# A change to a kernel

A Trainium2 kernel in Tile for eight cores. Each change is traced through the code before it is run; then its result is given, and at the end why.

## The inputs

From the reference program:

~~~python
D_MODEL = 1024
BATCH = 1
SEQ = 1024
DEPTH = 1
D_MIX = D_MODEL
ATT_WIDTH = D_MIX // 2
SSD_WIDTH = D_MIX - ATT_WIDTH
HEAD_DIM = 64
N_Q_HEADS = ATT_WIDTH // HEAD_DIM
N_KV_HEADS = 2
Q_PER_KV = N_Q_HEADS // N_KV_HEADS
ROPE_AXIS_DIM = HEAD_DIM // 2
ROPE_THETA = 10000.0
Q_BLOCK = 128
GRID_W = 64
SSD_HEAD_DIM = 64
SSD_HEADS = SSD_WIDTH // SSD_HEAD_DIM
SSD_GROUPS = 2
HEADS_PER_GROUP = SSD_HEADS // SSD_GROUPS
D_STATE = 128
CONV_WIDTH = 5
CONV_CH = SSD_WIDTH + 2 * SSD_GROUPS * D_STATE
CHUNK = 128
N_DIRS = 2
D_FF = 2816
PLE_DIM = 256
N_NORMS = 4
ALPHA = (2.0 * DEPTH) ** 0.25
BETA = (8.0 * DEPTH) ** -0.25
SPLIT_SIZES = [N_Q_HEADS * HEAD_DIM, N_KV_HEADS * HEAD_DIM, N_KV_HEADS * HEAD_DIM,
               SSD_WIDTH, SSD_WIDTH, SSD_GROUPS * D_STATE, SSD_GROUPS * D_STATE,
               N_DIRS * SSD_HEADS]
IN_PROJ_WIDTH = sum(SPLIT_SIZES)
SPLIT_POINTS = [int(v) for v in np.cumsum(SPLIT_SIZES)[:-1]]
LN_EPS = 1e-5
RMS_EPS = 1e-6
~~~

The reference program's inputs, by name, type and shape, before any split over the cores:

~~~text
x: bfloat16 [1, 1024, 1024]
p: bfloat16 [1, 1, 1024, 256]
ln_g: bfloat16 [1, 4, 1024]
ln_b: bfloat16 [1, 4, 1024]
ffn1_w_in: bfloat16 [1, 1024, 5632]
ffn1_w_out: bfloat16 [1, 2816, 1024]
w_in: bfloat16 [1, 1024, 2320]
q_norm: bfloat16 [1, 64]
k_norm: bfloat16 [1, 64]
conv_w: bfloat16 [1, 5, 1024]
conv_b: bfloat16 [1, 1024]
dt_bias: bfloat16 [1, 2, 8]
a_log: bfloat16 [1, 2, 8]
d_skip: bfloat16 [1, 8]
ssd_norm: bfloat16 [1, 512]
w_out: bfloat16 [1, 1024, 1024]
ffn2_w_in: bfloat16 [1, 1024, 5632]
ffn2_w_out: bfloat16 [1, 2816, 1024]
ple_w: bfloat16 [1, 256, 1024]
ple_gate_w: bfloat16 [1, 1024, 1024]
ple_gate_b: bfloat16 [1, 1024]
~~~

## The kernel

This version passes the check below. Parts that the changes do not touch are left out, as marked.

~~~python
import numpy as np
import concourse.bass as bass
import concourse.tile as tile
from concourse import mybir
from concourse.libnrt import (
    PhysicalAddress,
    get_dma_mask_from_physical,
    logical_to_physical_core_id,
)
BF = mybir.dt.bfloat16
F32 = mybir.dt.float32
A = mybir.AluOpType
F = mybir.ActivationFunctionType
X = mybir.AxisListType.X
E = mybir.EngineType
ALPHA = 2.0 ** 0.25
LN_EPS = 1e-5
RMS_EPS = 1e-6
NW = 18
CS = 1.0 / ALPHA
def input_shard_spec():
    return {
        "x": (None, "core_a", None),
        "p": (None, None, ("core_a", "core_b", "hbm"), None),
        "ffn1_w_out": (None, ("core_b", "hbm"), None),
        "ffn2_w_out": (None, ("core_b", "hbm"), None),
    }
def rope_tables():
    inv = 10000.0 ** (-np.arange(0, 32, 2, dtype=np.float32) / np.float32(32))
    row = np.repeat(np.arange(16, dtype=np.float32), 64)
    col = np.tile(np.arange(64, dtype=np.float32), 16)
    ang = np.concatenate([row[:, None] * inv, col[:, None] * inv], axis=-1)
    return np.concatenate([np.cos(ang), np.sin(ang)], axis=-1).astype(np.float32)
def peer(arm, rank):
    lg = arm.logical - arm.logical % 8 + rank
    ph = logical_to_physical_core_id(lg % 128, arm.node_id_4, trn_type="TRN2")
    return PhysicalAddress.from_phys(ph), get_dma_mask_from_physical(arm.pa.phys, ph)
def bc(ap, n):
    return ap.unsqueeze(2).to_broadcast([ap.shape[0], ap.shape[1], n])
def bmid(ap, n):
    return ap.unsqueeze(1).to_broadcast([ap.shape[0], n, ap.shape[1]])
def kernel(tc, ins, outs):
    nc = tc.nc
    out = outs[0]
    ALL = [list(range(8))]
# ... lines 46 to 49 left out
    with ExitStack() as st:
# ... lines 51 to 55 left out
        def bank(dtype=F32, shape=None):
            if shape is None:
                shape = [128, 512] if dtype == F32 else [128, 1024]
            return pp.tile(shape, dtype, name="bank", tag="bank")
        rvb = [ap.tile([128, 1024], BF, name=f"rv{b}") for b in range(3)]
        rv = {1: rvb, 2: rvb}
        halo = ap.tile([128, 10, 32], BF, name="halo")
        kvr = ap.tile([128, 8, 260], BF, name="kvr")
        str1 = ap.tile([128, 8, 130], F32, name="str1")
        str2 = ap.tile([128, 8, 128], BF, name="str2")
        x2p = [ap.tile([128, 8, 128], BF, name=f"x2p{b}") for b in range(3)]
        st.enter_context(tc.manual_schedule())
        x_tok = ap.tile([128, 4, 1024], BF, name="x_tok", tag="big")
# ... lines 69 to 73 left out
        def load_x(b):
            (nc.scalar if b < 2 else nc.scalar).dma_start(out=x_tok[:, b, :], in_=xin[bass.ds(offs[b] * 128, 128), :])
        units = []
        def ffn_units(win, wout):
            w3 = win[0].rearrange("(k p) n -> p k n", p=128)
            w2 = wout[0]
            for i in range(2):
                for u in range(2):
                    units.append(("c", w3, u * 2816 + i * 256))
            units.append(("l", w3))
            for j in range(2):
                units.append(("r", w2[j * 256:(j + 1) * 256, :]))
            units.append(("h", w2))
        win3 = ins["w_in"][0].rearrange("(k p) n -> p k n", p=128)
        U = {}
# ... lines 89 to 105 left out
        wdt = cst.tile([128, 8, 16], BF, name="wdt")
        def load_next():
            i = len(loaded)
            if i >= len(units):
                return
            how = units[i]
            if how[0] == "l":
                t = wp.tile([128, 8, 384], BF, name=f"w{i}", tag="wl", bufs=2)
                for d0, c0, n in ((0, 512, 192), (256, 3328, 128), (192, 3456, 64)):
                    nc.sync.dma_start(out=t[:, :, d0:d0 + n], in_=how[1][:, :, bass.ds(qrt * 704 + c0, n)])
                loaded.append(t)
                return
            t = wp.tile([128, 2048], BF, name=f"w{i}", tag="w")
            a = 8 if how[0] in "cn" else 2
            v = t[:].rearrange("p (a b) -> p a b", a=a)
            if how[0] == "c":
                if i < 1:
                    for h in range(2):
                        nc.sync.dma_start(out=v[:, h * 4:h * 4 + 4, :], in_=how[1][:, h * 4:h * 4 + 4, bass.ds(qrt * 704 + how[2], 256)])
                else:
                    nc.sync.dma_start(out=v, in_=how[1][:, :, bass.ds(qrt * 704 + how[2], 256)])
            elif how[0] == "n":
                nc.sync.dma_start(out=v, in_=win3[:, :, how[1]:how[1] + 256])
            elif how[0] == "r":
                nc.sync.dma_start(out=v, in_=how[1].rearrange("(k p) n -> p k n", p=128))
            else:
                nc.sync.dma_start(out=v[:, 0, :], in_=how[1][512:640, :])
                nc.gpsimd.memset(v[0:64, 1, :], 0.0)
                nc.sync.dma_start(out=v[64:128, 1, :], in_=how[1][640:704, :])
            loaded.append(v)
            if i == U["kv"]:
                nc.sync.dma_start(out=wdt[:], in_=win3[:, :, 2304:2320])
        def w(key, off=0):
            return loaded[U[key] + off]
# ... lines 140 to 146 left out
        gscr = nc.dram_tensor("gscr", [8, 64], BF)
        gn = []
        gscr1 = nc.dram_tensor("gscr1", [4, 16], F32)
        def gate1(src):
            nc.sync.dma_start(out=gscr1[0:1, 0:4], in_=src)
        def gate(src):
            nc.sync.dma_start(out=gscr[len(gn):len(gn) + 1, 0:8], in_=src)
            gn.append(1)
        ident = cst.tile([128, 128], BF, name="ident")
        nc.gpsimd.memset(ident[:], 1.0)
        nc.gpsimd.affine_select(out=ident[:], in_=ident[:], pattern=[[-1, 128]], base=0,
                                channel_multiplier=1, compare_op=A.is_equal, fill=0.0)
        nc.gpsimd.memset(halo[:], 0.0)
        tri = cst.tile([128, 2, 128], BF, name="tri")
# ... lines 161 to 165 left out
        mneg = cst.tile([128, 2, 128], BF, name="mneg")
        nc.gpsimd.tensor_scalar(mneg[:], tri[:], -1.0, 30000.0, A.add, A.mult)
        onesb = cst.tile([128, 128], BF, name="onesb")
        nc.gpsimd.memset(onesb[:], 1.0)
        nhalf = cst.tile([128, 2], F32, name="nhalf")
        nc.gpsimd.memset(nhalf[:], -0.5)
        epst = cst.tile([128, 2], F32, name="epst")
        nc.gpsimd.memset(epst[:, 0:1], LN_EPS * CS * CS)
        nc.gpsimd.memset(epst[:, 1:2], RMS_EPS)
        ones1 = cst.tile([1, 128], BF, name="ones1")
        nc.gpsimd.memset(ones1[:], 1.0)
        pv = cst.tile([15, 1024], BF, name="pv")
# ... lines 178 to 185 left out
        def bcast_load(src, n, nm):
            t = cst.tile([128, n], BF, name=nm)
            nc.sync.dma_start(out=t[:], in_=src.to_broadcast([128, n]))
            return t
# ... lines 190 to 194 left out
        gb = cst.tile([1, 1024], BF, name="gb")
# ... lines 196 to 200 left out
        p_tok = cst.tile([128, 256], BF, name="p_tok")
        nc.sync.dma_start(out=p_tok[:], in_=ins["p"][0, 0])
        rtab = nc.inline_tensor(rope_tables(), name="rope_tab")
        cs = cst.tile([128, 2, 32], F32, name="cs")
        nc.sync.dma_start(out=cs[:], in_=rtab[bass.ds(pid_s * 128, 128), :].rearrange("p (t i) -> p t i", t=2))
        avec = cst.tile([128, 16], F32, name="avec")
        def mk_rope(nw, scale, nm):
            t = cst.tile([128, 4, 32], F32, name=nm)
            w2 = nw[:].rearrange("p (i t) -> p t i", t=2)
            for a, (c, w) in enumerate(((0, 0), (1, 1), (1, 0), (0, 1))):
                nc.vector.tensor_tensor(t[:, a, :], cs[:, c, :], w2[:, w, :], A.mult)
            if scale != 1.0:
                nc.vector.tensor_scalar(t[:], t[:], scale, None, A.mult)
            return t
        while len(loaded) < U["mix"]:
# ... lines 216 to 220 left out
        ) as cc:
            sm = cc.sems
            pid_p = nc.gpsimd.partition_id()
            def send(b, dst, src, sem):
                for arm in tc.SwitchCoreId([E.Pool], n=512):
                    pa, mask = peer(arm, (arm.logical % 8) ^ b)
                    cc.remote_dma(dst, src, remote_sem=sem, pid=pa.pnc, routing_id=pa.rid, dma_engine_mask=mask)
            ka = ap.tile([128, 2, 8, 128], BF, name="ka", tag="A")
            nc.gpsimd.memset(ka[64:128], 0.0)
            nc.gpsimd.memset(ka[64:66], 1.0)
            qaT = ap.tile([128, 8, 128], BF, name="qaT", tag="qaT")
            nc.gpsimd.memset(qaT[64:128], 0.0)
            AT = cst.tile([128, 2, 128], BF, name="AT")
            nc.gpsimd.memset(AT[:], 0.0)
            sel = cst.tile([128, 2, 16], BF, name="sel")
            nc.gpsimd.tensor_tensor(sel[:, 0, :], ident[:, 0:16], ident[:, 32:48], A.add)
            nc.gpsimd.tensor_scalar(sel[:, 1, :], sel[:, 0, :], -1.0, None, A.mult)
            kvs = ap.tile([128, 260], BF, name="kvs")
            nc.gpsimd.memset(kvs[:, 128:260], 1.0)
            wps = bank()
            for _ in range(36):
                nc.tensor.matmul(wps[:, 0:128], ident[:], ident[:], start=True, stop=True)
            xT = ap.tile([128, 8, 512], BF, name="xT", tag="B8")
            def mk_xT(b):
                for h in range(2):
                    ps = bank(BF)
                    for k in range(4):
                        nc.tensor.transpose(ps[:, k * 128:(k + 1) * 128], x_tok[:, b, (h * 4 + k) * 128:(h * 4 + k + 1) * 128], ident[:])
                    pv3 = ps[:, 0:512].rearrange("p (k t) -> p k t", k=4)
                    if h:
                        nc.scalar.activation(xT[:, 4:8, b * 128:(b + 1) * 128], pv3, F.Copy)
                    else:
                        nc.vector.tensor_copy(xT[:, 0:4, b * 128:(b + 1) * 128], pv3)
            pt_ps = bank(BF)
            def mk_ptv():
              for c in range(8):
                nc.tensor.transpose(pt_ps[:, c * 16:c * 16 + 15], pv[:, c * 128:(c + 1) * 128], ident[0:15, 0:15])
              nc.vector.tensor_copy(ptv[:], pt_ps[:, 0:128].rearrange("p (c r) -> p c r", r=16)[:, :, 0:15])
              nc.vector.tensor_scalar(nssT[:], ptv[:, 0:4, 14], 0.5 * CS, None, A.mult)
            ptv = cst.tile([128, 8, 15], F32, name="ptv")
            nssT = cst.tile([128, 4], F32, name="nssT")
            def gT(i, k):
                return ptv[:, k, 6 + i:7 + i]
            def bT(i, k):
                return ptv[:, k, 10 + i:11 + i]
            cdiag = ap.tile([128, 8, 5, 128], BF, name="cdiag", tag="big")
            def mk_cdiag(c):
                for t in range(5):
                    nc.vector.tensor_scalar(cdiag[:, c, t, :], ident[:], ptv[:, c, t:t + 1], None, A.mult)
            def h_fin(hT, j, G, Uu, up_psum_shift=False):
                sg = wk.tile([128, 512], BF, name="sg", tag="sg")
                if j < 5:
                    nc.scalar.activation(sg[:], G[:], F.Silu)
                    nc.vector.scalar_tensor_tensor(hT[:, j, :], sg[:], 0.5 * CS, Uu[:], A.mult, A.mult)
                else:
                    nc.scalar.activation(sg[64:128, :], G[0:64, :], F.Silu)
                    nc.vector.scalar_tensor_tensor(hT[64:128, 5, :], sg[64:128, :], 0.5 * CS, G[64:128, :], A.mult, A.mult)
            def h_lhs(key, j, u, k):
                if j < 4:
                    return w(key, 2 * (j // 2) + u)[:, k, j % 2 * 128:(j % 2 + 1) * 128]
                if j == 4:
                    return w(key, 4)[:, k, u * 256:u * 256 + 128]
                return w(key, 4)[:, k, 128:256]
            def h_mm(key, j, u, o, rhs):
                for k in range(8):
                    nc.tensor.matmul(o, h_lhs(key, j, u, k), rhs[:, k, :], start=(k == 0), stop=(k == 7))
            def ffn_out(key, hT, b, hf, last):
                ps = bank()
                c = slice(hf * 512, (hf + 1) * 512)
                t = slice(b * 128, (b + 1) * 128)
                for j in range(5):
                    nc.tensor.matmul(ps[:], hT[:, j, t], w(key, 5 + j // 2)[:, j % 2, c], start=(j == 0), stop=False)
                nc.tensor.matmul(ps[:], hT[:, 5, t], w(key, 7)[:, 1, c], start=False, stop=last)
                return ps
            def resid(ps, xk, hf, last=False):
                for kk in range(4):
                    nc.tensor.matmul(ps[:, kk * 128:(kk + 1) * 128], xk(hf * 4 + kk), ident[:], start=False, stop=last and kk == 3)
            def ffn_tail(key, hT, xk, rvs, sem0):
                for b in (3, 2, 1):
                    snd = wk.tile([128, 1024], BF, name="snd", tag="snd", bufs=2)
                    for hf in range(2):
                        po = ffn_out(key, hT, b, hf, True)
                        if hf:
                            nc.scalar.activation(snd[:, 512:1024], po[:], F.Copy)
                        else:
                            nc.vector.tensor_copy(snd[:, 0:512], po[:])
                    send(b, rvs[b - 1][:], snd[:], sm[sem0 + b - 1])
                own = []
# ... lines 309 to 314 left out
                for b in (3, 2, 1):
                    for hf in range(2):
                        nc.tensor.matmul(own[hf][:], ident[:], rvs[b - 1][:, hf * 512:(hf + 1) * 512], start=False, stop=(b == 1))
                return own
            def rsq(o, i, scale, e):
                nc.scalar.activation(o, i, F.Ln, bias=epst[:, e:e + 1], scale=scale)
                nc.scalar.activation(o, o, F.Exp, scale=-0.5)
            def rsp(o, i, m, e):
                nc.vector.tensor_scalar(o, i, m, e, A.mult, A.add)
                nc.gpsimd.tensor_tensor(o, o, nhalf[:, 0:o.shape[1]], A.pow)
            def ln_stats(zz, pool=False):
                stt = wk.tile([128, 2, 6], F32, name="stt")
                mv = wk.tile([128, 2], F32, name="mv")
                rs = wk.tile([128, 1], F32, name="rs")
                nb = wk.tile([128, 1], F32, name="nb")
# ... lines 330 to 332 left out
                if pool:
                    rsp(rs[:], mv[:, 1:2], 1.0, EPS)
                else:
                    rsq(rs[:], mv[:, 1:2], 1.0, 0)
                nc.vector.scalar_tensor_tensor(nb[:], mv[:, 0:1], -1.0, rs[:], A.mult, A.mult)
                return mv, rs, nb
            EPS = LN_EPS * CS * CS
            def ln_full(i, zz, xh, dst):
                warm(9)
                mv, rs, nb = ln_stats(zz)
                for c in range(2):
                    cc_ = slice(c * 256, c * 256 + 256)
                    nc.vector.tensor_scalar(xh[:, c * 256:c * 256 + 256], zz[0][:, cc_], mv[:, 0:1], rs[:], A.subtract, A.mult)
                    nc.scalar.activation(xh[:, 512 + c * 256:768 + c * 256], zz[1][:, cc_], F.Identity, bias=nb[:], scale=rs[:])
                srcs = {}
                for eng, ks in ((0, (0, 1)), (1, (4, 5)), (0, (2, 3)), (1, (6,)), (0, (7,))):
                    tb = bank(BF)
                    for a, k in enumerate(ks):
                        src = tb[:, a * 128:(a + 1) * 128]
                        nc.tensor.transpose(src, xh[:, k * 128:(k + 1) * 128], ident[:])
                        srcs[k] = src
                for eng, k in ((0, 0), (1, 4), (0, 1), (1, 5), (0, 2), (1, 6), (0, 3), (0, 7)):
                    if eng == 0:
                        nc.vector.tensor_scalar(dst(k), srcs[k], gT(i, k), bT(i, k), A.mult, A.add)
                    else:
                        nc.scalar.activation(dst(k), srcs[k], F.Identity, bias=bT(i, k), scale=gT(i, k))
            def warm(n):
                wb = bank()
                for _ in range(n):
                    nc.tensor.matmul(wb[:], ident[:], bmid(ident[:], 4), start=True, stop=True)
            nc.scalar.preload_act_table_set("silu_and_others")
            hT = ap.tile([128, 6, 512], BF, name="hT", tag="hT")
            nc.gpsimd.memset(hT[0:64, 5, :], 0.0)
            g0 = [(bank(), bank()) for j in range(2)]
            def g0mm(u, b):
                for j in range(2):
                    h_mm("f1", j, u, g0[j][u][:, b * 128:(b + 1) * 128], xT[:, :, b * 128:(b + 1) * 128])
# ... lines 370 to 384 left out
            for j in range(2, 6):
                G = bank()
                h_mm("f1", j, 0, G[:], xT)
                Uu = None
                if j < 5:
                    Uu = bank()
# ... lines 391 to 396 left out
            nc.scalar.preload_act_table_set("natural_log_exp_and_others")
            nc.scalar.activation(avec[:], alog[:], F.Exp)
            nc.vector.tensor_scalar(avec[:], avec[:], -1.0, None, A.mult)
            z = ffn_tail("f1", hT, lambda k: xT[:, k, 0:128], rv[1], 0)
            xh = ap.tile([128, 1024], BF, name="xh", tag="xh")
            x1e = ap.tile([128, 8, 192], BF, name="x1e")
            ln_full(0, [z[0][:], z[1][:]], xh, lambda k: x1e[:, k, 32:160])
            edge = ap.tile([128, 8, 4], BF, name="edge")
# ... lines 405 to 421 left out
            class Rope:
                def __init__(self, ps, nh, tab, nm):
                    self.nh, self.tab, self.nm = nh, tab, nm
                    self.ps = ps
                    self.sq = ap.tile([128, nh, 64], F32, name=f"sq{nm}", tag="xh" if nm == "q" else "sqk")
                    self.ss = wk.tile([128, nh], F32, name=f"ss{nm}")
                def norm(self):
                    nc.scalar.activation(self.sq[:], self.ps.rearrange("p (h d) -> p h d", d=64), F.Square)
                    nc.vector.tensor_reduce(self.ss[:], self.sq[:], X, A.add)
                    rsq(self.ss[:], self.ss[:], 1.0 / 64, 1)
                def rot1(self):
                    nh, nm = self.nh, self.nm
                    v = self.ps.rearrange("p (h i t) -> p t h i", t=2, i=32)
                    m = ap.tile([128, 4, nh, 32], F32, name=f"m{nm}", tag=f"m{nm}")
                    for a, s in enumerate((0, 1, 0, 1)):
                        nc.vector.tensor_tensor(m[:, a], v[:, s], bmid(self.tab[:, a, :], nh), A.mult)
                    self.m = m
                def rot2(self):
                    nh, nm, m = self.nh, self.nm, self.m
                    self.r = ap.tile([128, 2, nh, 32], F32, name=f"r{nm}", tag=f"r{nm}")
                    nc.vector.tensor_tensor(self.r[:, 0], m[:, 0], m[:, 1], A.subtract)
                    nc.vector.tensor_tensor(self.r[:, 1], m[:, 2], m[:, 3], A.add)
                def scale(self, eng, dst):
                    for t in range(2):
                        eng.tensor_tensor(dst[:, :, t * 32:(t + 1) * 32], self.r[:, t], bc(self.ss[:], 32), A.mult)
            krot = ap.tile([128, 2, 64], BF, name="krot")
            rk = Rope(psk[:, 0:128], 2, ktab, "k")
            dt = ap.tile([128, 16], F32, name="dt")
            dr = wk.tile([128, 16], F32, name="dr")
            da = wk.tile([128, 16], F32, name="da")
            rk.norm()
            nc.vector.tensor_tensor(dr[:], psd[:, 0:16], dtb[:], A.add)
            nc.vector.scalar_tensor_tensor(da[:], dr[:], -1.0, dr[:], A.mult, A.max)
            rk.rot1()
            rk.rot2()
            nc.scalar.activation(da[:], da[:], F.Exp, scale=-1.0)
            nc.scalar.activation(da[:], da[:], F.Ln, bias=1.0)
            rk.scale(nc.vector, krot[:])
            nc.scalar.activation(kvs[:, 128:260].rearrange("p (g e) -> p g e", g=2)[:, :, 0:64],
                                 psk[:, 128:256].rearrange("p (g d) -> p g d", g=2), F.Copy)
            pskt = bank(BF)
            nc.tensor.transpose(pskt[:, 0:128], krot[:].rearrange("p g d -> p (g d)"), ident[:])
            nc.vector.tensor_copy(kvs[:, 0:128], pskt[:, 0:128])
            inc = cc.remote_dma_broadcast_einops(kvr[:], kvs[:], remote_sem=sm[7], repeat="R p f -> S p R f")
            cc.wait_inc(sm[7], inc, acquire=[kvr[:]])
            nc.vector.scalar_tensor_tensor(dt[:], dr[:], 0.0, da[:], A.max, A.add)
            adt = ap.tile([128, 16], F32, name="adt")
            nc.vector.tensor_tensor(adt[:], dt[:], avec[:], A.mult)
            ahl = ap.tile([128, 2, 16], BF, name="ahl")
# ... lines 471 to 475 left out
            GRP = ((4, 5, 0), (1, 2, 3), (6, 7))
            SLOT = {c: i for i, c in enumerate((4, 5, 0, 1, 2, 3, 6, 7))}
            xbT = ap.tile([128, 8, 132], BF, name="xbT", tag="xbT")
            cTs = [ap.tile([128, 128], BF, name=f"cT{c}") for c in range(8)]
            def proj(gi, hook=None):
                ps = bank()
                grp = GRP[gi]
                for a, c in enumerate(grp):
                    if a == 2 and hook is not None:
                        hook()
                    for k in range(8):
                        nc.tensor.matmul(ps[:, a * 132:(a + 1) * 132], w(("x0", "x1", "bb", "cc")[c // 2])[:, k, c % 2 * 128:(c % 2 + 1) * 128], x1e[:, k, 30:162],
                                         start=(k == 0), stop=(k == 7))
                n = len(grp)
                s0 = SLOT[grp[0]]
                return lambda: nc.scalar.activation(xbT[:, s0:s0 + n, :].rearrange("p c t -> p (c t)"), ps[:, 0:n * 132], F.Copy)
            def conv(gi):
                ps = bank()
                grp = GRP[gi]
                for a, c in enumerate(grp):
                    for t in range(5):
                        nc.tensor.matmul(ps[:, a * 128:(a + 1) * 128], cdiag[:, c, t, :], xbT[:, SLOT[c], t:t + 128],
                                         start=(t == 0), stop=(t == 4))
                for a, c in enumerate(grp):
                    nc.scalar.activation(cTs[c][:], ps[:, a * 128:(a + 1) * 128], F.Silu, bias=ptv[:, c, 5:6])
            psa = bank()
            psaT = bank()
            def mk_psa():
                for o, l, r in ((slice(0, 8), tri[:, 0, :], slice(0, 8)), (slice(8, 16), tri[:, 1, :], slice(8, 16)), (slice(16, 32), onesb[:], slice(0, 16))):
                    for i in range(2):
                        nc.tensor.matmul(psa[:, o], l, ahl[:, i, r], start=(i == 0), stop=(i == 1))
                for i in range(2):
                    nc.tensor.matmul(psaT[0:16, 0:256], ahl[:, i, :], tri[:].rearrange("p d t -> p (d t)"), start=(i == 0), stop=(i == 1))
            ev0 = proj(0, mk_psa)
            ac = ap.tile([128, 32], F32, name="ac")
            nc.vector.tensor_copy(ac[:], psa[:, 0:32])
            wdec = ap.tile([128, 16], F32, name="wdec")
            nc.vector.tensor_tensor(wdec[:], ac[:, 16:32], ac[:, 0:16], A.subtract)
            rq.rot2()
            nc.scalar.activation(wdec[:], wdec[:], F.Exp)
            eout = ap.tile([128, 16], F32, name="eout")
            nc.scalar.activation(eout[:], ac[:, 0:16], F.Exp)
            sst = ap.tile([128, 8, 130], F32, name="sst", tag="C")
            nc.scalar.activation(sst[:, :, 128:130], ac[:, 16:32].rearrange("p (d h) -> p h d", d=2), F.Exp)
            ev0()
            qaug = ap.tile([128, 8, 66], BF, name="qaug")
# ... lines 522 to 524 left out
            for _ in range(2):
                load_next()
            rq.scale(nc.vector, qaug[:])
            nc.vector.tensor_tensor(wdec[:], wdec[:], dt[:], A.mult)
            mx = ap.tile([128, 8, 2], F32, name="mx")
            nm = ap.tile([128, 8], F32, name="nm")
            def smm(h):
                pss = []
                for kh in range(2):
                    ps = bank()
                    nc.tensor.matmul(ps[:], qaT[:, h, :], ka[:, h // 4, kh * 4:kh * 4 + 4, :].rearrange("p c t -> p (c t)"), start=True, stop=True)
                    pss.append(ps)
                return pss
            def smr(h, pss):
                for kh in range(2):
                    nc.vector.tensor_reduce(mx[:, h, kh:kh + 1], pss[kh][:], X, A.max)
            def smax(h):
                smr(h, smm(h))
            proj(1)()
            nc.scalar.preload_act_table_set("silu_and_others")
            nc.scalar.activation(AT[0:16].rearrange("p d t -> p (d t)"), psaT[0:16, 0:256], F.Copy)
            conv(0)
            nc.vector.tensor_tensor(AT[32:48].rearrange("p d t -> p (d t)"), psaT[0:16, 0:256], AT[0:16].rearrange("p d t -> p (d t)"), A.subtract)
            psqa = bank(BF)
            for h in range(8):
                nc.tensor.transpose(psqa[0:64, h * 128:(h + 1) * 128], qaug[:, h, 0:64], ident[:])
            nc.vector.tensor_copy(qaT[0:64].rearrange("p h t -> p (h t)"), psqa[0:64, :])
            conv(1)
# ... lines 553 to 556 left out
            xs = ap.tile([128, 8, 64], BF, name="xs")
            btok = ap.tile([128, 2, 128], BF, name="btok")
            psx = bank(BF)
            for g in range(2):
                nc.tensor.transpose(psx[:, 512 + g * 128:512 + (g + 1) * 128], cTs[4 + g][:], ident[:])
            for c in range(4):
                nc.tensor.transpose(psx[:, c * 128:(c + 1) * 128], cTs[c][:], ident[:])
            nc.vector.tensor_copy(btok[:].rearrange("p g n -> p (g n)"), psx[:, 512:768])
            nc.vector.tensor_copy(xs[:].rearrange("p h d -> p (h d)"), psx[:, 0:512])
            s2 = smm(2)
            conv(2)
            psz = []
            def zproj(hf):
                if hf == 0:
                    psz.append(bank())
                for k in range(8):
                    nc.tensor.matmul(psz[0][:, hf * 256:(hf + 1) * 256], x1c[k], w(f"z{hf}")[:, k, :], start=(k == 0), stop=(k == 7))
            xws = []
            for d in range(2):
                xw = wk.tile([128, 8, 64], BF, name="xw")
                (nc.gpsimd if d else nc.vector).tensor_tensor(xw[:], xs[:], bc(wdec[:, d * 8:(d + 1) * 8], 64), A.mult)
                xws.append(xw)
            smr(2, s2)
            def mk_st(d):
                pss = bank()
                for g in range(2):
                    nc.tensor.matmul(pss[:, g * 256:(g + 1) * 256], btok[:, g, :],
                                     xws[d][:, g * 4:(g + 1) * 4, :].rearrange("p h d -> p (h d)"), start=True, stop=True)
                nc.scalar.activation(sst[:, :, d * 64:d * 64 + 64], pss[:].rearrange("p (h d) -> p h d", d=64), F.Copy)
            mk_st(0)
            smax(3)
            mk_st(1)
            nc.scalar.preload_act_table_set("exp_and_others")
            inc = cc.remote_dma_broadcast_einops(str1[:], sst[:], remote_sem=sm[8], rearrange="R p S f -> S p R f")
            cc.wait_inc(sm[8], inc, acquire=[str1[:]])
            def smax_fin(g):
                hs = slice(g * 4, g * 4 + 4)
                nc.vector.tensor_tensor(nm[:, hs], mx[:, hs, 0], mx[:, hs, 1], A.max)
                nc.vector.tensor_scalar(qaug[:, hs, 64], nm[:, hs], -1.0, None, A.mult)
                nc.vector.scalar_tensor_tensor(qaug[:, hs, 65], nm[:, hs], -1.0, qaug[:, hs, 64], A.mult, A.subtract)
                psm2 = bank(BF)
                for r in range(4):
                    nc.tensor.transpose(psm2[0:2, r * 128:(r + 1) * 128], qaug[:, g * 4 + r, 64:66], ident[:])
                return lambda: nc.scalar.activation(qaT[64:66, hs, :].rearrange("p h t -> p (h t)"), psm2[0:2, 0:512], F.Copy)
            xds = [ap.tile([128, 8, 64], BF, name=f"xd{d}") for d in range(2)]
            xk = ap.tile([128, 8, 64], BF, name="xk")
            mma = ap.tile([128, 4, 4, 128], BF, name="mma", tag="hT")
            def lmat(d, g):
                j0 = d * 8 + g * 4
                psb = bank()
                nc.tensor.matmul(psb[:], AT[:, d, :], sel[:, 1, j0:j0 + 4].unsqueeze(2).to_broadcast([128, 4, 128]), start=True, stop=False)
                nc.tensor.matmul(psb[:], ident[:], bmid(mneg[:, d, :], 4), start=False, stop=False)
                for r in range(4):
                    nc.tensor.matmul(psb[:, r * 128:(r + 1) * 128], sel[:, 0, j0 + r:j0 + r + 1].to_broadcast([128, 128]), AT[:, d, :], start=False, stop=(r == 3))
                nc.scalar.activation(mma[:, d * 2 + g].rearrange("p r l -> p (r l)"), psb[:], F.Exp)
            def mmul(d, g):
                nc.gpsimd.tensor_tensor(mma[:, d * 2 + g], mma[:, d * 2 + g], bmid(cbt[:, g, :], 4), A.mult)
            ptb = ap.tile([128, 8, 512], BF, name="ptb", tag="B8")
            att = ap.tile([128, 8, 64], BF, name="att")
            def sT(g, kt):
                ps = bank()
                nc.tensor.matmul(ps[:], ka[:, g, kt, :], qaT[:, g * 4:(g + 1) * 4, :].rearrange("p h t -> p (h t)"),
                                 start=True, stop=True)
                nc.scalar.activation(ptb[:, kt, :], ps[:], F.Exp)
            def pvm(g):
                po = bank()
                for r in range(4):
                    for kt in range(8):
                        nc.tensor.matmul(po[:, r * 65:(r + 1) * 65], ptb[:, kt, r * 128:(r + 1) * 128],
                                         kvr[:, kt, 128 + g * 66:128 + g * 66 + 65], start=(kt == 0), stop=(kt == 7))
                return po
            def pvd(g, po):
                pv4 = po[:, 0:260].rearrange("p (r e) -> p r e", e=65)
                rec = wk.tile([128, 4], F32, name="rec")
                nc.vector.reciprocal(rec[:], pv4[:, :, 64])
                nc.vector.scalar_tensor_tensor(att[:, g * 4:(g + 1) * 4, :], pv4[:, :, 0:64], CS, bc(rec[:], 64), A.mult, A.mult)
            gate1(str1[0:1, 0, 0:4])
            for _ in range(3):
                load_next()
            pscb = bank()
            for g in range(2):
                nc.tensor.matmul(pscb[:, g * 128:(g + 1) * 128], cTs[4 + g][:], cTs[6 + g][:], start=True, stop=True)
            cbt = ap.tile([128, 2, 128], BF, name="cbt")
            nc.scalar.activation(cbt[:].rearrange("p g l -> p (g l)"), pscb[:, 0:256], F.Copy)
            for d in range(2):
                nc.gpsimd.tensor_tensor(xds[d][:], xs[:], bc(dt[:, d * 8:d * 8 + 8], 64), A.mult)
            lmat(0, 0)
            mmul(0, 0)
            s4 = smm(4)
            fb = smax_fin(0)
            smr(4, s4)
            fb()
            lmat(0, 1)
            prev = ap.tile([128, 8, 2, 64], F32, name="prev", tag="mq")
            prevb = ap.tile([128, 8, 2, 64], BF, name="prevb", tag="pb")
            nc.gpsimd.memset(prev[:, 0, 0, :], 0.0)
            nc.gpsimd.memset(prev[:, 7, 1, :], 0.0)
            mmul(0, 1)
            s5 = smm(5)
            for kt in range(3):
                sT(0, kt)
            smr(5, s5)
            for i in range(7):
                nc.vector.scalar_tensor_tensor(prev[:, i + 1, 0, :], prev[:, i, 0, :], str1[:, i, 128:129],
                                               str1[:, i, 0:64], A.mult, A.add)
                j = 7 - i
                nc.vector.scalar_tensor_tensor(prev[:, j - 1, 1, :], prev[:, j, 1, :], str1[:, j, 129:130],
                                               str1[:, j, 64:128], A.mult, A.add)
            nc.gpsimd.tensor_copy(prevb[:], prev[:])
            inc = cc.remote_dma_broadcast_einops(str2[:], prevb[:].rearrange("p c d n -> p c (d n)"), remote_sem=sm[9], rearrange="R p S f -> S p R f")
            cc.wait_inc(sm[9], inc, acquire=[str2[:]])
            nc.gpsimd.tensor_tensor(xk[:], xs[:], bc(dsk[:], 64), A.mult)
            s6 = smm(6)
            sT(0, 3)
            sT(0, 4)
            lmat(1, 0)
            mmul(1, 0)
            smr(6, s6)
            s7 = smm(7)
            sT(0, 5)
            smr(7, s7)
            lmat(1, 1)
            mmul(1, 1)
            sT(0, 6)
            sT(0, 7)
            zproj(0)
            zproj(1)
            zth = ap.tile([128, 512], BF, name="zth")
            nc.scalar.activation(zth[:], psz[0][:], F.Tanh, scale=0.5)
            po0 = pvm(0)
            fb = smax_fin(1)
            fb()
            for kt in range(4):
                sT(1, kt)
            gate(str2[0:1, 0, 0:8])
            while len(loaded) < U["f2"] + 8:
                load_next()
            zs = ap.tile([128, 512], BF, name="zs")
            nc.vector.scalar_tensor_tensor(zs[:], zth[:], 1.0, psz[0][:], A.add, A.mult)
            pvd(0, po0)
            psos = []
            for d in range(2):
                pso = bank()
                for g in range(2):
                    nc.tensor.matmul(pso[:, g * 256:(g + 1) * 256], cTs[6 + g][:], str2[:, g * 4:(g + 1) * 4, d * 64:(d + 1) * 64],
                                     start=True, stop=True)
                psos.append(pso)
            yos = []
            for d in range(2):
                yo = ap.tile([128, 8, 64], BF, name=f"yo{d}")
                nc.vector.tensor_tensor(yo[:], psos[d][:].rearrange("p (h d) -> p h d", d=64), bc(eout[:, d * 8:(d + 1) * 8], 64), A.mult)
                yos.append(yo)
            psy = bank()
            nc.tensor.matmul(psy[:], ident[:], xk[:].rearrange("p h d -> p (h d)"), start=True, stop=False)
            for h in range(8):
                g, r = divmod(h, 4)
                for d in range(2):
                    nc.tensor.matmul(psy[:, h * 64:(h + 1) * 64], mma[:, d * 2 + g, r, :], xds[d][:, h, :], start=False, stop=False)
            sT(1, 4)
            for d in range(2):
                nc.tensor.matmul(psy[:], ident[:], yos[d][:].rearrange("p h d -> p (h d)"), start=False, stop=(d == 1))
            yf = ap.tile([128, 512], BF, name="yf")
            nc.vector.tensor_tensor(yf[:], psy[:], zs[:], A.mult)
            mixT = ap.tile([128, 8, 128], BF, name="mixT", tag="pbm")
            def attT(g):
                psm = bank(BF)
                for c in range(2):
                    nc.tensor.transpose(psm[:, c * 128:(c + 1) * 128], att[:, g * 4 + c * 2:g * 4 + c * 2 + 2, :].rearrange("p h d -> p (h d)"), ident[:])
                nc.vector.tensor_copy(mixT[:, g * 2:g * 2 + 2, :].rearrange("p k t -> p (k t)"), psm[:, 0:256])
            def omm(ks, last=False, hfs=(0, 1)):
                for hf in hfs:
                    s = slice(hf * 512, hf * 512 + 512)
                    for k in ks:
                        nc.tensor.matmul(zz[hf][:], mixT[:, k, :], w("mix", k // 2)[:, k % 2, s], start=False, stop=(last and k == ks[-1]))
            sT(1, 5)
            attT(0)
            sT(1, 6)
            zz = [bank(), bank()]
            for hf in range(2):
                for kk in range(4):
                    nc.tensor.matmul(zz[hf][:, kk * 128:(kk + 1) * 128], x1c[hf * 4 + kk], ident[:], start=(kk == 0), stop=False)
            yst = wk.tile([128, 2, 6], F32, name="yst")
            ymv = wk.tile([128, 2, 2], F32, name="ymv")
            ys = wk.tile([128, 2], F32, name="ys")
            for g in range(2):
                nc.vector.bn_stats(yst[:, g, :], yf[:, g * 256:(g + 1) * 256])
                nc.vector.bn_aggr(ymv[:, g, :], yst[:, g, :])
            nc.vector.tensor_tensor(ys[:], ymv[:, :, 0], ymv[:, :, 0], A.mult)
            nc.vector.tensor_tensor(ys[:], ys[:], ymv[:, :, 1], A.add)
            rsp(ys[:], ys[:], 0.25, RMS_EPS)
            sT(1, 7)
            omm((0, 1))
            so = ap.tile([128, 512], BF, name="so")
            for g in range(2):
                s = slice(g * 256, (g + 1) * 256)
                nc.vector.tensor_scalar(so[:, s], yf[:, s], ys[:, g:g + 1], None, A.mult)
            po1 = pvm(1)
            psn = bank(BF)
            for c in range(4):
                nc.tensor.transpose(psn[:, c * 128:(c + 1) * 128], so[:, c * 128:(c + 1) * 128], ident[:])
            nc.vector.tensor_tensor(mixT[:, 4:8, :], psn[:, 0:512].rearrange("p (c t) -> p c t", c=4), bc(nssT[:], 128), A.mult)
            pvd(1, po1)
            omm((4, 5, 6, 7), hfs=(0,))
            attT(1)
            omm((4, 5, 6, 7), hfs=(1,))
            omm((2, 3), True)
            zz = [a[:] for a in zz]
            nc.scalar.preload_act_table_set("natural_log_exp_and_others")
            xh2 = ap.tile([128, 1024], BF, name="xh2", tag="xh")
            x2o = ap.tile([128, 8, 128], BF, name="x2o")
            ln_full(1, zz, xh2, lambda k: x2o[:, k, :])
            nc.scalar.preload_act_table_set("silu_and_others")
            for arm in tc.SwitchCoreId([E.Pool], n=512):
                for b in (1, 2, 3):
                    pa, mask = peer(arm, (arm.logical % 8) ^ b)
                    cc.remote_dma(x2p[b - 1][:], x2o[:], remote_sem=sm[9 + b], pid=pa.pnc, routing_id=pa.rid, dma_engine_mask=mask)
            for b in (1, 2, 3):
                cc.wait_inc(sm[9 + b], 16, acquire=[x2p[b - 1][:]])
            for b in (1, 2, 3):
                gate(x2p[b - 1][0:1, 0, 0:8])
            while len(loaded) < len(units):
                load_next()
            pT = ap.tile([128, 2, 128], BF, name="pT")
            psp = bank(BF)
            for k in range(2):
                nc.tensor.transpose(psp[:, k * 128:(k + 1) * 128], p_tok[:, k * 128:(k + 1) * 128], ident[:])
            nc.vector.tensor_scalar(pT[:].rearrange("p k t -> p (k t)"), psp[:, 0:256], 0.5 * CS, None, A.mult)
            hT2 = ap.tile([128, 6, 512], BF, name="hT2", tag="hT")
            nc.gpsimd.memset(hT2[0:64, 5, :], 0.0)
            xb = [x2o] + x2p
            def h2(j, G, Uu, bs):
                for b in bs:
                    for u in range(2 if j < 5 else 1):
                        h_mm("f2", j, u, (G, Uu)[u][:, b * 128:(b + 1) * 128], xb[b])
            GU = [(bank(), bank()) for j in range(4)]
            for j in range(4):
                h2(j, *GU[j], (0,))
            for j in range(4):
                h2(j, *GU[j], (1, 2, 3))
                h_fin(hT2, j, *GU[j])
            for j in range(4, 6):
                G = bank()
                Uu = bank() if j < 5 else None
                h2(j, G, Uu, (0, 1, 2, 3))
                if j == 4:
                    eh = ap.tile([128, 1024], BF, name="eh", tag="rq")
                    for hf in range(2):
                        ps = bank()
                        for k in range(2):
                            nc.tensor.matmul(ps[:], pT[:, k, :], w("ple")[:, k, hf * 512:(hf + 1) * 512], start=(k == 0), stop=(k == 1))
                        nc.scalar.activation(eh[:, hf * 512:(hf + 1) * 512], ps[:], F.Copy)
                h_fin(hT2, j, G, Uu)
            nc.scalar.preload_act_table_set("natural_log_exp_and_others")
            z3 = ffn_tail("f2", hT2, lambda k: x2o[:, k, :], rv[2], 3)
            xh3 = ap.tile([128, 1024], BF, name="xh3", tag="xh")
            x3T = ap.tile([128, 8, 128], BF, name="x3T", tag="xbT")
            ln_full(2, [z3[0][:], z3[1][:]], xh3, lambda k: x3T[:, k, :])
            nc.scalar.preload_act_table_set("silu_and_others")
            z4 = ap.tile([128, 1024], F32, name="z4", tag="mq")
            pa4 = []
            for hf in range(2):
                s = slice(hf * 512, hf * 512 + 512)
                ps4 = bank()
                nc.tensor.matmul(ps4[:], ident[:], eh[:, s], start=True, stop=False)
                resid(ps4, lambda k: x3T[:, k, :], hf, True)
                pa4.append(ps4)
            for hf in range(2):
                s = slice(hf * 512, hf * 512 + 512)
                ps = bank()
                nc.tensor.matmul(ps[:], ones1[:], gb[:, s], start=True, stop=False)
                for k in range(8):
                    nc.tensor.matmul(ps[:], x3T[:, k, :], w("g", k // 2)[:, k % 2, s], start=False, stop=(k == 7))
                th = wk.tile([128, 512], BF, name="th")
                nc.scalar.activation(th[:], ps[:], F.Tanh, scale=0.5)
                nc.vector.tensor_tensor(th[:], th[:], eh[:, s], A.mult)
                nc.vector.tensor_tensor(z4[:, s], th[:], pa4[hf][:], A.add)
            nc.scalar.preload_act_table_set("natural_log_exp_and_others")
            mv, rs, nb = ln_stats([z4[:, 0:512], z4[:, 512:1024]])
        fin = []
        finb = ap.tile([128, 4, 1024], BF, name="finb", tag="big")
        fin = [finb[:, 0:2], finb[:, 2:4]]
        for i, tg in enumerate(("A", "C")):
            f2 = ap.tile([128, 2, 1024], BF, name=f"fin{i}", tag=tg)
            fin.append(f2[:])
        with tc.collective(replica_groups=ALL, shared_outs=fin, sems=14) as c2:
            for hf in range(2):
                s = slice(hf * 512, hf * 512 + 512)
                fo = fin[0][:, 0, s]
                nc.scalar.activation(fo, z4[:, s], F.Identity, bias=nb[:], scale=rs[:])
                nc.vector.tensor_tensor(fo, fo, lng4[:, s], A.mult)
                nc.vector.tensor_tensor(fo, fo, lnb4[:, s], A.add)
                for arm in tc.SwitchCoreId([E.Pool], n=512):
                    me = arm.logical % 8
                    if me:
                        pa, mask = peer(arm, 0)
                        c2.remote_dma(fin[me // 2][:, me % 2, s], fo, remote_sem=c2.sems[hf * 7 + me - 1], pid=pa.pnc, routing_id=pa.rid, dma_engine_mask=mask)
                    else:
                        if hf == 0:
                            c2.wait_entry_barrier(synchronizes=fin)
# ... lines 856 to 859 left out
            for arm in tc.SwitchCoreId([E.SP, E.Activation], n=512):
                if arm.logical % 8 == 0:
                    for hf in range(2):
                        s = slice(hf * 512, hf * 512 + 512)
                        for r in range(4):
                            (nc.sync if r % 2 else nc.scalar).dma_start(
                                out=out[0, r * 256:(r + 1) * 256, s].rearrange("(r p) c -> p r c", p=128), in_=fin[r][:, :, s])
~~~

## The check

Each version is built for the chip and then run in the instruction-level simulator with its race detector on. The run must end, and the outputs must be finite and agree with the reference within bounds. A version can fail by a data race, a semaphore race, a deadlock, NaN or inf, wrong values, a read of memory that it has not written, or a refusal by the build. The simulator fills memory that was never written with NaN and refuses most reads of bytes that still belong to an earlier tile. Tile gives a tile its slot at its first write; tiles of one tag take their slots in the order in which the code first writes them, while other ready work may be reordered; a deadlock over slots is found when the kernel is built.

## Change 1, to the kernel above

~~~diff
--- before.py
+++ after.py
@@ -618,9 +618,9 @@
                 nc.tensor.matmul(ps[:], ka[:, g, kt, :], qaT[:, g * 4:(g + 1) * 4, :].rearrange("p h t -> p (h t)"),
                                  start=True, stop=True)
                 nc.scalar.activation(ptb[:, kt, :], ps[:], F.Exp)
-            def pvm(g):
-                po = bank()
-                for r in range(4):
+            def pvm(g, po=None, rs=range(4)):
+                po = bank() if po is None else po
+                for r in rs:
                     for kt in range(8):
                         nc.tensor.matmul(po[:, r * 65:(r + 1) * 65], ptb[:, kt, r * 128:(r + 1) * 128],
                                          kvr[:, kt, 128 + g * 66:128 + g * 66 + 65], start=(kt == 0), stop=(kt == 7))
@@ -683,17 +683,16 @@
             zproj(1)
             zth = ap.tile([128, 512], BF, name="zth")
             nc.scalar.activation(zth[:], psz[0][:], F.Tanh, scale=0.5)
-            po0 = pvm(0)
             fb = smax_fin(1)
+            po0 = pvm(0, None, (0, 1))
             fb()
+            zs = ap.tile([128, 512], BF, name="zs")
+            nc.vector.scalar_tensor_tensor(zs[:], zth[:], 1.0, psz[0][:], A.add, A.mult)
             for kt in range(4):
                 sT(1, kt)
             gate(str2[0:1, 0, 0:8])
             while len(loaded) < U["f2"] + 8:
                 load_next()
-            zs = ap.tile([128, 512], BF, name="zs")
-            nc.vector.scalar_tensor_tensor(zs[:], zth[:], 1.0, psz[0][:], A.add, A.mult)
-            pvd(0, po0)
             psos = []
             for d in range(2):
                 pso = bank()
@@ -706,13 +705,15 @@
                 yo = ap.tile([128, 8, 64], BF, name=f"yo{d}")
                 nc.vector.tensor_tensor(yo[:], psos[d][:].rearrange("p (h d) -> p h d", d=64), bc(eout[:, d * 8:(d + 1) * 8], 64), A.mult)
                 yos.append(yo)
+            pvm(0, po0, (2, 3))
+            pvd(0, po0)
+            sT(1, 4)
             psy = bank()
             nc.tensor.matmul(psy[:], ident[:], xk[:].rearrange("p h d -> p (h d)"), start=True, stop=False)
             for h in range(8):
                 g, r = divmod(h, 4)
                 for d in range(2):
                     nc.tensor.matmul(psy[:, h * 64:(h + 1) * 64], mma[:, d * 2 + g, r, :], xds[d][:, h, :], start=False, stop=False)
-            sT(1, 4)
             for d in range(2):
                 nc.tensor.matmul(psy[:], ident[:], yos[d][:].rearrange("p h d -> p (h d)"), start=False, stop=(d == 1))
             yf = ap.tile([128, 512], BF, name="yf")
@@ -751,15 +752,16 @@
                 s = slice(g * 256, (g + 1) * 256)
                 nc.vector.tensor_scalar(so[:, s], yf[:, s], ys[:, g:g + 1], None, A.mult)
             po1 = pvm(1)
-            psn = bank(BF)
+            psn = [bank(BF), bank(BF)]
             for c in range(4):
-                nc.tensor.transpose(psn[:, c * 128:(c + 1) * 128], so[:, c * 128:(c + 1) * 128], ident[:])
-            nc.vector.tensor_tensor(mixT[:, 4:8, :], psn[:, 0:512].rearrange("p (c t) -> p c t", c=4), bc(nssT[:], 128), A.mult)
+                nc.tensor.transpose(psn[c // 2][:, c % 2 * 128:(c % 2 + 1) * 128], so[:, c * 128:(c + 1) * 128], ident[:])
             pvd(1, po1)
-            omm((4, 5, 6, 7), hfs=(0,))
             attT(1)
-            omm((4, 5, 6, 7), hfs=(1,))
-            omm((2, 3), True)
+            for c in range(2):
+                nc.vector.tensor_scalar(mixT[:, 4 + c, :], psn[0][:, c * 128:(c + 1) * 128], nssT[:, c:c + 1], None, A.mult)
+                nc.scalar.activation(mixT[:, 6 + c, :], psn[1][:, c * 128:(c + 1) * 128], F.Copy, scale=nssT[:, c + 2:c + 3])
+            omm((2, 3))
+            omm((4, 5, 6, 7), True)
             zz = [a[:] for a in zz]
             nc.scalar.preload_act_table_set("natural_log_exp_and_others")
             xh2 = ap.tile([128, 1024], BF, name="xh2", tag="xh")
~~~

### Trace

1. The hunks in order.
 - `pvm(g, po=None, rs=range(4))`: may reuse a given bank and run a subset of heads r. It touches tag "bank", `ptb`, `kvr`.
 - `smax_fin(1)` now precedes the first half `pvm(0, None, (0, 1))`. `zs` moves ahead of the `sT(1, 0..3)` loop. `pvd(0, po0)` leaves this place.
 - After `yos`: `pvm(0, po0, (2, 3))`, `pvd(0, po0)`, `sT(1, 4)`. The `sT(1, 4)` inside the psy group is removed.
 - `psn` becomes two banks. Their evacuation to `mixT[:, 4:8]` becomes two `tensor_scalar` and two ScalarE `activation(F.Copy, scale=nssT[:, c + 2:c + 3])`.
 - The `omm` order becomes (2,3), then (4,5,6,7) with last=True, after `attT(1)`.

2. The `pvm` signature. `pvm(0, None, (0, 1))` creates the bank and returns it. `pvm(0, po0, (2, 3))` writes columns 130:195 and 195:260 of the same tile. `pvm(1)` uses the default range(4). Does the second call's start=True damage r=0,1? The Trainium skill's PSUM page says `first_mm` clears the bits over the bank and quadrants, not the data, and r=0 and r=1 are closed groups by then (stop at kt=7). Each later r accumulates its own columns after its own start. Columns 0:130 keep their sums, so bank sharing is sound.

3. What the second half of `pvm` reads. Its stationary operand is `ptb[:, kt, r * 128:(r + 1) * 128]` for kt 0..7: with r=2 that is columns 256:384, with r=3 columns 384:512. The writer is `sT(g, kt)`: `nc.scalar.activation(ptb[:, kt, :], ps[:], F.Exp)`, which writes all 512 columns for that kt. `ptb` is declared once, as `ap.tile([128, 8, 512], BF, name="ptb", tag="B8")`, with no index over g. So group 0 and group 1 use the same bytes. Question: does any `sT(1, ...)` come between the two halves?

4. The code order after the change, by hand:
 - `sT(0, 0..7)` fill ptb rows 0..7 with group 0, heads 0..3.
 - `pvm(0, None, (0, 1))` reads columns 0:256 of rows 0..7: all group 0, correct.
 - `fb()`, `zs`, then `for kt in range(4): sT(1, kt)`. Trip kt=0 writes `ptb[:, 0, 0:512]` with group 1's exponentials (heads 4..7), trip kt=2 does so for row 2, and the last trip, kt=3, for row 3.
 - `psos`, `yos`.
 - `pvm(0, po0, (2, 3))`: for r=2, kt=0 it reads `ptb[:, 0, 256:384]`, now head 6's probabilities. Rows 1..3 are the same. At kt=4 it reads `ptb[:, 4, 256:384]`, still head 2, because `sT(1, 4)` comes after. kt=7 is head 2 too.
 - For r=3, rows 0..3 hold head 7 and rows 4..7 hold head 3.
 In the old code `pvm(0)` ran all four heads before the first `sT(1, 0)`, so the overwrite came after the last read.

5. Could the dependency tracking give the old data? The write by `sT(1, 0)` precedes the read in the trace, so the tracked dependency is read-after-write: the matmul waits for the Exp. The order is definite, so this is no race. The bytes have been written and belong to the live tile `ptb`, so it is not an unwritten read either. The order alone makes the contents wrong.

6. Consequence. po0 columns 130:194 and 195:259 hold sums over keys of chunks 0..3 weighted by heads 6,7 and of chunks 4..7 weighted by heads 2,3. Columns 194 and 259 hold the same mixed denominators. Each head has its own subtracted maximum (rows 64:66 of `qaT`), so even the relative scale of the two halves is wrong. All exponentials are positive and the ones column gives a positive denominator, so `reciprocal` stays finite. `att[:, 2:4, :]` is a weighted mean of V with wrong weights. It goes through `attT(0)` into `mixT[:, 1, :]` and `omm((0, 1))` into the output on every core. No later line recomputes it.

7. Does holding po0 longer jam the banks? The `GU` list alone keeps eight banks live, so there are eight. After po0 come four `sT(1, 0..3)` banks and two psos, six more; then the second half and `pvd` free po0. The next banks, for `sT(1, 4)` and psy, can take psm2's or po0's slot in turn. psm2 was freed by `fb()`, and psz by the earlier `zs`. No wait cycle forms.

8. Engine order around it. On TensorE, the psm2 transposes and first half precede `sT(1, 0)`, whose input `qaT` group 1 rows come from `fb()`. On VectorE, `zs` waits for `zth`, issued earlier on ScalarE. `yo` waits on psos and str2, and str2's broadcast needs nothing after it. `pvd` waits for the second half, which waits for the Exp of `sT(1, 3)`. ScalarE does not wait for `pvd` there. These waits all point backwards in code order.

9. `psn` as a list. Chunks 0,1 go to `psn[0]` columns 0:256, chunks 2,3 to `psn[1]`. The reads `psn[0][:, c*128:(c+1)*128]` on VectorE and `psn[1]` on ScalarE cover the written columns, in separate banks. nssT columns c and c+2 match chunks c and c+2. mixT slots 4,5,6,7 are each written once before `omm((4, 5, 6, 7), True)`. ScalarE takes scale as a per-partition pointer according to the Trainium skill; whether the builder takes it with F.Copy specifically is not stated there, a small residual refusal risk.

10. The accumulation into zz. zz starts with the x1c matmuls; (0,1), (2,3), (4..7) follow with start=False, and stop falls on k=7. Every k from 0 to 7 appears once per half. `attT(1)` writes `mixT[:, 2:4]` before `omm((2, 3))`. Addition order alone differs.

11. Banks near the tail: zz0, zz1, `sT(1, 7)`, po1, psn0, psn1, attT's bank, then the warm bank makes eight. The first transposes in `ln_full` may take zz0's slot, and they need `xh`, whose producers are the readers of zz0. Backward order again. The omitted lines in `ln_stats` and `ffn_tail` do not bear on this.

12. Weighing. The overwrite of `ptb` rows 0..3 before heads 2 and 3 are read is certain on every schedule, with finite results. It affects two of eight attention heads at every token. A loose bound could hide it, since attention averages are small against the residual stream, and that is the main route to a pass. The F.Copy pointer scale is a lesser possibility. The forecast is wrong values.

Verdict before the run: it gives wrong values (chance of passing: 12 in 100).

### Result

The version produced NaN or inf.

~~~text
concourse.bass_interp.WorkerFailure: Worker process crashed during simulation: 1 (exit code 1), 2 (exit code 1), 3 (exit code 1), 4 (exit code 1), 5 (exit code 1), 6 (exit code 1), 7 (exit code 1), 8 (exit code 1)
Worker 1 raised bass_rust.NonfiniteError: rec_2829 has 2816 nonfinite elements, 8.59375%
(The other workers' errors are in this exception's `raised`, and on stderr.)
~~~

## Trying a fix

Step 4 found the overwrite of `ptb` rows 0 to 3, but step 6's finite reciprocal fails. The 32768 elements are `bc(rec[:], 64)`, 128 x 4 x 64; 2816 / 64 gives 44 nonfinite reciprocals, likely zero denominators where both mixed halves underflow. Separate group buffers keep the split.

~~~diff
--- before.py
+++ after.py
@@ -612,5 +612,5 @@
             def mmul(d, g):
                 nc.gpsimd.tensor_tensor(mma[:, d * 2 + g], mma[:, d * 2 + g], bmid(cbt[:, g, :], 4), A.mult)
-            ptb = ap.tile([128, 8, 512], BF, name="ptb", tag="B8")
+            ptb = [ap.tile([128, 8, 512], BF, name=f"ptb{g}", tag=tg) for g, tg in enumerate(("B8", "big"))]
             att = ap.tile([128, 8, 64], BF, name="att")
             def sT(g, kt):
@@ -618,10 +618,10 @@
                 nc.tensor.matmul(ps[:], ka[:, g, kt, :], qaT[:, g * 4:(g + 1) * 4, :].rearrange("p h t -> p (h t)"),
                                  start=True, stop=True)
-                nc.scalar.activation(ptb[:, kt, :], ps[:], F.Exp)
+                nc.scalar.activation(ptb[g][:, kt, :], ps[:], F.Exp)
             def pvm(g, po=None, rs=range(4)):
                 po = bank() if po is None else po
                 for r in rs:
                     for kt in range(8):
-                        nc.tensor.matmul(po[:, r * 65:(r + 1) * 65], ptb[:, kt, r * 128:(r + 1) * 128],
+                        nc.tensor.matmul(po[:, r * 65:(r + 1) * 65], ptb[g][:, kt, r * 128:(r + 1) * 128],
                                          kvr[:, kt, 128 + g * 66:128 + g * 66 + 65], start=(kt == 0), stop=(kt == 7))
                 return po
~~~

Group 1 no longer overwrites what heads 2 and 3 read. The second buffer takes 8192 bytes per partition in tag "big", where `cdiag` already takes 10240 and is last read by `conv(2)`; `finb` comes after `pvm(1)`. No space is added. The remaining risks are a left-out user of that tag and a fault past `rec`, such as the scaled Copy. Passing is likely. Chance of passing: 88 in 100.

The patched version passed the check.

The pass agrees with separate buffers curing the fault, and both halves of `pvm(0)` stay where the change put them. It does not show that the bad reciprocals came from zero sums, and the patched version was not run on a chip. The patch gives up no line of the change. It keeps the "big" slot in use until `pvm(1)` has read it, so `finb` waits for that. The three edits were tested only together.

## Why change 1 failed

The rule comes from the code: a probability buffer must keep its bytes until the last head has read them. Before the change, one `ptb` served both groups safely, because `pvm(0)` read all four heads before `sT(1, 0)` wrote.

A whole softmax row contains its own maximum, whose exponential is near 1. A mixed row need not, so its sum has no such floor.

On a chip the same ordered overwrite puts wrong probabilities into the attention output, so a chip is harmed as well, whether or not a sum underflows there (not run).

The trace in hindsight. Steps 3 to 5 found the overwrite. Step 6 went wrong: "All exponentials are positive and the ones column gives a positive denominator, so `reciprocal` stays finite." That holds for real numbers; in floating point a far negative exponent gives exactly 0.

`smax_fin` takes each maximum over both `kh` halves, that is, all eight chunks. Step 6 even noted that each head has its own maximum, but did not ask whether the maximal key was still in the mixed sum. `pvd` divides with no floor, so the risk was visible before the run. How far the scores spread was not printed, so inf was a possibility to rank, not a certainty.

Step 12 repeated the error with "finite results", and its hope that a loose bound would hide the fault fell with it. The doubt in step 9 over `F.Copy` with a pointer scale was empty: the patched version keeps that line and passed.

To carry over. When a softmax sum is split, a shared probability buffer must not be refilled before the last part has read it: a refill that changes what a later part reads makes the weights wrong, whatever the scores. To tell whether such wrong data stay finite, ask whether the mixed sum still contains a key at the maximum subtracted for it. Without one the denominator can underflow to 0 and the reciprocal turn infinite.
